# A change to a kernel

A Trainium2 kernel in Tile for eight cores. Each change is traced through the code before it is run; then its result is given, and at the end why.

## The inputs

From the reference program:

~~~python
D_MODEL = 1024
BATCH = 1
SEQ = 512
DEPTH = 1
MEM_LEN = 256
MIX_WIDTH = 768
N_BRANCHES = 3
RNN_BLOCKS = 8
RNN_BLOCK = MIX_WIDTH // RNN_BLOCKS
RNN_CONV = 4
LRU_C = 8.0
GLA_HEADS = 4
GLA_DK = MIX_WIDTH // 2 // GLA_HEADS
GLA_DV = MIX_WIDTH // GLA_HEADS
GLA_LOW_RANK = 16
GLA_NORMALIZER = 16.0
GLA_CHUNK = 64
MEM_HEADS = 4
MEM_HEAD_DIM = MIX_WIDTH // MEM_HEADS
D_FF = 3 * D_MODEL
FFN_CONV = 3
EPS = 1e-6
IN_SPLITS = (MIX_WIDTH, GLA_HEADS * GLA_DK, GLA_HEADS * GLA_DK, GLA_HEADS * GLA_DV,
             GLA_HEADS * GLA_DV, GLA_LOW_RANK, MEM_HEADS * MEM_HEAD_DIM, N_BRANCHES * D_MODEL)
N_IN = sum(IN_SPLITS)
kernel_name = "hybrid_rglru_gla_memxattn_convffn"
~~~

The reference program's inputs, by name, type and shape, before any split over the cores:

~~~text
x: bfloat16 [1, 512, 1024]
mem: bfloat16 [1, 256, 1024]
norm_mix: bfloat16 [1, 1024]
w_in: bfloat16 [1, 1024, 6928]
rnn_conv_w: bfloat16 [1, 4, 768]
rnn_conv_b: bfloat16 [1, 768]
rg_w_a: bfloat16 [1, 8, 96, 96]
rg_b_a: bfloat16 [1, 8, 96]
rg_w_x: bfloat16 [1, 8, 96, 96]
rg_b_x: bfloat16 [1, 8, 96]
rg_lambda: bfloat16 [1, 768]
gla_w_decay: bfloat16 [1, 16, 384]
gla_b_decay: bfloat16 [1, 384]
gla_norm: bfloat16 [1, 768]
mem_norm: bfloat16 [1, 1024]
w_mem_kv: bfloat16 [1, 1024, 1536]
w_branch: bfloat16 [1, 3, 768, 1024]
w_out: bfloat16 [1, 1024, 1024]
norm_ffn: bfloat16 [1, 1024]
w_up: bfloat16 [1, 1024, 6144]
ffn_conv_w: bfloat16 [1, 3, 6144]
ffn_conv_b: bfloat16 [1, 6144]
w_down: bfloat16 [1, 3072, 1024]
final_norm: bfloat16 [1024]
~~~

## The kernel

This version passes the check below.

~~~python
import concourse.bass as bass
import concourse.tile as tile
from concourse import mybir
BF = mybir.dt.bfloat16
F32 = mybir.dt.float32
A = mybir.AluOpType
ACT = mybir.ActivationFunctionType
ALL8 = ("core_a", "core_b", "hbm")
EPS = 1e-6
ET = mybir.EngineType
NLE = "natural_log_exp_and_others"
EXPO = "exp_and_others"
GELU = "gelu_apprx_tanh_and_others"
def input_shard_spec():
    return {
        "rnn_conv_w": (None, None, ALL8),
        "rnn_conv_b": (None, ALL8),
        "rg_w_a": (None, ALL8, None, None),
        "rg_b_a": (None, ALL8, None),
        "rg_w_x": (None, ALL8, None, None),
        "rg_b_x": (None, ALL8, None),
        "rg_lambda": (None, ALL8),
        "gla_w_decay": (None, None, ("core_a", "core_b")),
        "gla_b_decay": (None, ("core_a", "core_b")),
        "gla_norm": (None, ALL8),
        "w_branch": (None, None, None, ALL8),
        "w_out": (None, None, ALL8),
        "norm_ffn": (None, ALL8),
        "w_down": (None, None, ALL8),
        "final_norm": (ALL8,),
    }
def kernel(tc, ins, outs):
    nc = tc.nc
    out = outs[0]
    x = ins["x"]
    mem = ins["mem"]
    w_in = ins["w_in"]
    w_kv = ins["w_mem_kv"]
    w_up = ins["w_up"]
    sp, act, dve, pool, pe = nc.sync, nc.scalar, nc.vector, nc.gpsimd, nc.tensor
    pid_s = sp.partition_id()
    pid_a = act.partition_id()
    pid_g = pool.partition_id()
    half_off = (pe.partition_id() % 2) * 256
    half2 = (dve.partition_id() % 2) * 2
    with (
        tc.sbuf_pool(name="w", bufs=1) as wp,
        tc.psum_pool(name="ps", bufs=8) as pp,
    ):
        def T(shape, dt, name, tag=None, bufs=None):
            kw = {}
            if tag:
                kw["tag"] = tag
            if bufs:
                kw["bufs"] = bufs
            return wp.tile(shape, dt, name=name, **kw)
        def PS(name):
            return pp.tile([128, 512], F32, name=name, tag="mm")
        ga = T([96, 8, 512], BF, "ga")
        gb = T([96, 8, 512], BF, "gb")
        gc = T([96, 8, 2, 256], BF, "gc")
        gm = [T([128, 8, 128], BF, f"gm{q}") for q in range(4)]
        gx = [T([128, 8, 130], BF, f"gx{q}") for q in range(4)]
        gact = [[T([128, 8, 256], BF, f"gact{s}{j}") for j in range(3)] for s in range(2)]
        gy = [T([128, 8, 130], BF, f"gy{q}") for q in range(4)]
        recv = [ga, gb, gc, *gm, *gx, *gact[0], *gact[1], *gy]
        with (
            tc.collective(
                replica_groups=[list(range(8))],
                shared_outs=[t[:] for t in recv],
                sems=len(recv),
            ) as cc,
            tc.manual_schedule(engines={ET.PE, ET.Activation, ET.DVE, ET.Pool, ET.SP}),
        ):
            sem_of = {id(t): s for t, s in zip(recv, cc.sems)}
            def gather(dst, src):
                s = sem_of[id(dst)]
                pat = "R p f -> S p R f" if len(dst.shape) == 3 else "R p a f -> S p R a f"
                inc = cc.remote_dma_broadcast_einops(dst[:], src, remote_sem=s, repeat=pat)
                cc.wait_inc(s, inc, acquire=[dst[:]])
            nrow = T([16, 128], BF, "nrow")
            act.dma_start(out=nrow[0:8, :], in_=ins["norm_mix"][0].rearrange("(k p) -> k p", p=128))
            act.dma_start(out=nrow[8:16, :], in_=ins["mem_norm"][0].rearrange("(k p) -> k p", p=128))
            act.preload_act_table_set(NLE)
            ident = T([128, 128], BF, "ident")
            pool.memset(ident[:], 0.0)
            pool.affine_select(out=ident[:], in_=ident[:], compare_op=A.not_equal, fill=1.0, base=0,
                               pattern=[[-1, 128]], channel_multiplier=1)
            ones = T([128, 128], BF, "ones")
            dve.memset(ones[:], 1.0)
            cst = T([128, 4], F32, "cst")
            dve.memset(cst[:, 0:1], EPS)
            dve.memset(cst[:, 1:2], 1.0)
            dve.memset(cst[:, 2:3], 1e-30)
            dve.memset(cst[:, 3:4], -1.3862943611198906)
            c_eps, c_one, c_tiny, c_lnq = (cst[:, i:i + 1] for i in range(4))
            mhalf = T([128, 2], F32, "mhalf")
            dve.memset(mhalf[:], -0.5)
            rmask = T([96, 8, 64], F32, "rmask", tag="tR")
            dve.memset(rmask[:], 1.0)
            dve.memset(rmask[:, :, 0:1], 0.0)
            zz = T([112, 3 + 512], BF, "zz")
            dve.memset(zz[0:96, 0:3], 0.0)
            def pload(shape, dt, name, src, sub=None):
                t = T(shape, dt, name)
                pool.dma_start(out=t[:] if sub is None else sub(t), in_=src)
                return t
            prow = T([10, 96], BF, "prow")
            pool.dma_start(out=prow[0:4, :], in_=ins["rnn_conv_w"][0])
            pool.dma_start(out=prow[4:5, :], in_=ins["gla_b_decay"][:, :])
            pool.dma_start(out=prow[5:6, :], in_=ins["rnn_conv_b"][:, :])
            pool.dma_start(out=prow[6:7, :], in_=ins["rg_lambda"][:, :])
            pool.dma_start(out=prow[7:8, :], in_=ins["rg_b_a"][0])
            pool.dma_start(out=prow[8:9, :], in_=ins["rg_b_x"][0])
            pool.dma_start(out=prow[9:10, :], in_=ins["gla_norm"][:, :])
            wdec = pload([112, 96], BF, "wdec", ins["gla_w_decay"][0], lambda t: t[96:112, :])
            rga = pload([96, 96], BF, "rga", ins["rg_w_a"][0, 0])
            rgx = pload([96, 96], BF, "rgx", ins["rg_w_x"][0, 0])
            nffn_f = pload([128, 1], F32, "nffn_f", ins["norm_ffn"][0].unsqueeze(1))
            fcw_f = T([128, 2, 3, 3], F32, "fcw_f")
            fcb_f = T([128, 2, 3], F32, "fcb_f")
            par_n = T([128, 16], F32, "par_n")
            par_c = T([96, 10], F32, "par_c")
            nmix_f, nmem_f = par_n[:, 0:8], par_n[:, 8:16]
            rcw_f, bdec_f, rcb_f, rlam_f, rba_f, rbx_f, gln_f = (
                par_c[:, a:b] for a, b in ((0, 4), (4, 5), (5, 6), (6, 7), (7, 8), (8, 9), (9, 10)))
            xt = T([128, 4, 1024], BF, "xt", tag="tA")
            for j in range(4):
                sp.dma_start(out=xt[:, j, :], in_=x[0, j * 128:(j + 1) * 128, :])
            memt = T([128, 2, 1024], BF, "memt", tag="tG")
            def kcols(src, c0, n):
                return src[0, :, bass.ds(c0, n)].rearrange("(k p) n -> p k n", p=128)
            def wcols(name, src, c0, n):
                t = T([128, 8, n], BF, name)
                sp.dma_start(out=t[:], in_=kcols(src, c0, n))
                return t
            head = pid_s // 2
            other = pid_s + 1 - 2 * (pid_s % 2)
            wrd = T([128, 8, 112], BF, "wrd")
            sp.dma_start(out=wrd[:, :, 0:96], in_=kcols(w_in, pid_s * 96, 96))
            sp.dma_start(out=wrd[:, :, 96:112], in_=w_in[0, :, 3072:3088].rearrange("(k p) n -> p k n", p=128))
            wqkv = T([128, 8, 384], BF, "wqkv", tag="tQ")
            for i, c0 in enumerate((head * 96 + 1152, head * 96 + 768, pid_s * 96 + 1536, other * 96 + 1536)):
                sp.dma_start(out=wqkv[:, :, i * 96:(i + 1) * 96], in_=kcols(w_in, c0, 96))
                if i == 1:
                    for j in range(2):
                        sp.dma_start(out=memt[:, j, :], in_=mem[0, j * 128:(j + 1) * 128, :])
            wk, wq, wv = wqkv[:, :, 0:96], wqkv[:, :, 96:192], wqkv[:, :, 192:384]
            wg = wcols("wg", w_in, pid_s * 96 + 2304, 96)
            wkv = T([128, 8, 2, 192], BF, "wkv", tag="tW")
            for e in range(2):
                sp.dma_start(out=wkv[:, :, e, :], in_=kcols(w_kv, head * 192 + 768 * e, 192))
            wmq = wcols("wmq", w_in, head * 192 + 3088, 192)
            wgt = [wcols(f"wgt{n}", w_in, pid_s * 128 + (3856 + 1024 * n), 128) for n in range(3)]
            wb = T([96, 3, 8, 128], BF, "wb")
            for n in (0, 1, 2):
                sp.dma_start(out=wb[:, n], in_=ins["w_branch"][0, n].rearrange("(r p) d -> p r d", p=96))
            xc = T([128, 4, 128], BF, "xc")
            sp.dma_start(out=xc[:], in_=x[0, :, bass.ds(pid_s * 128, 128)].rearrange("(j p) d -> p j d", p=128))
            wo = T([128, 8, 128], BF, "wo")
            sp.dma_start(out=wo[:], in_=ins["w_out"][0].rearrange("(k p) d -> p k d", p=128))
            wu = T([128, 8, 2, 384], BF, "wu")
            sp.dma_start(out=wu[:, :, 0, :], in_=kcols(w_up, pid_s * 384, 384))
            junk_a = T([128, 1024], BF, "junk_a")
            junk_v = T([128, 1024], BF, "junk_v", tag="tJ")
            def stat(eng, src, j, ssq):
                if eng is act:
                    act.activation(junk_a[:], src[:, j, :], ACT.Square, accum_out=ssq[:, j:j + 1])
                else:
                    dve.scalar_tensor_tensor(junk_v[:], src[:, j, :], 1.0, src[:, j, :], A.mult, A.mult,
                                             accum_out=ssq[:, j:j + 1])
            def rstd_small(rst, ssq):
                act.activation(rst, ssq, ACT.Ln, bias=c_eps, scale=1.0 / 1024)
                act.activation(rst, rst, ACT.Exp, scale=-0.5)
            def scaled(eng, dst, src, sc):
                if eng is act:
                    act.mul(dst, src, sc)
                else:
                    dve.tensor_scalar(dst, src, sc, None, A.mult)
            hT = T([128, 8, 512], BF, "hT", tag="tB")
            ssqx = T([128, 4], F32, "ssqx")
            rstx = T([128, 4], F32, "rstx")
            ones_f = T([128, 128], F32, "ones_f")
            dve.memset(ones_f[:], 1.0)
            def warm(n):
                ps = PS("warm")
                for _ in range(n):
                    pe.matmul(ps[:], ones[:], ones[:].unsqueeze(1).to_broadcast([128, 4, 128]), start=True, stop=True)
            warm(6)
            stat(act, xt, 0, ssqx)
            stat(dve, xt, 1, ssqx)
            for hx in range(2):
                banks = [PS(f"trx{hx}{b}") for b in range(4)]
                for jj in range(2):
                    j = 2 * hx + jj
                    for k in range(8):
                        c0 = (k % 2) * 256 + jj * 128
                        pe.matmul(banks[k // 2][:, c0:c0 + 128], xt[:, j, k * 128:(k + 1) * 128], ident[:],
                                  start=True, stop=True)
                    if j == 0:
                        ps_par = PS("ps_par")
                        pe.matmul(ps_par[:, 0:16], nrow[:], ident[0:16, 0:16], start=True, stop=True)
                        act.copy(par_n[:], ps_par[:, 0:16])
                for k in range(8):
                    scaled(act if k // 2 % 2 == 0 else dve, hT[:, k, hx * 256:(hx + 1) * 256],
                           banks[k // 2][:, (k % 2) * 256:(k % 2 + 1) * 256], nmix_f[:, k:k + 1])
            stat(act, xt, 2, ssqx)
            stat(dve, xt, 3, ssqx)
            rstd_small(rstx[:], ssqx[:])
            dgx = T([128, 4, 128], F32, "dgx", tag="dg")
            for j in range(4):
                scaled(dve if j % 2 == 0 else act, dgx[:, j, :], ident[:], rstx[:, j:j + 1])
            KORD = (0, 2, 1, 3, 4, 6, 5, 7)
            def mm8(ps, m, w, k0=0, k1=8):
                for i in range(k0, k1):
                    k = KORD[i]
                    pe.matmul(ps[0:m, :], w(k), hT[:, k, :], start=(i == 0), stop=(i == 7))
            def proj_T(w, m, name):
                ps = PS(name)
                mm8(ps, m, w)
                return ps
            ps_rd = proj_T(lambda k: wrd[:, k, :], 112, "ps_rd")
            ps_k = PS("ps_k")
            mm8(ps_k, 96, lambda k: wk[:, k, :], 0, 6)
            ps_pc = PS("ps_pc")
            pe.matmul(ps_pc[0:96, 0:10], prow[:], ident[0:10, 0:10], start=True, stop=True)
            act.copy(par_c[:], ps_pc[0:96, 0:10])
            ps_bc = PS("ps_bc")
            for j in range(4):
                pe.matmul(ps_bc[:, j * 128:(j + 1) * 128], ones_f[:], dgx[:, j, :], start=True, stop=True)
            mm8(ps_k, 96, lambda k: wk[:, k, :], 6, 8)
            ps_q = PS("ps_q")
            mm8(ps_q, 96, lambda k: wq[:, k, :], 0, 4)
            rbc = T([128, 512], F32, "rbc")
            act.copy(rbc[:], ps_bc[:])
            ssqm = T([128, 2], F32, "ssqm")
            rstm = T([128, 2], F32, "rstm")
            stat(dve, memt, 0, ssqm)
            dve.tensor_tensor(zz[:, 3:515], ps_rd[0:112, :], rbc[0:112, :], A.mult)
            stat(dve, memt, 1, ssqm)
            rdiag = T([96, 4, 96], BF, "rdiag")
            for k in range(4):
                pool.tensor_scalar(rdiag[:, k, :], ident[0:96, 0:96], rcw_f[:, k:k + 1], None, A.mult)
            hb = T([96, 2], F32, "hb")
            pool.tensor_scalar(hb[:, 0:1], rba_f, 0.5, None, A.mult)
            pool.tensor_scalar(hb[:, 1:2], rbx_f, 0.5, None, A.mult)
            gn4 = T([96, 1], F32, "gn4")
            pool.tensor_scalar(gn4[:], gln_f, 0.25, None, A.mult)
            mask = T([128, 128], BF, "mask")
            pool.memset(mask[:], 1.0)
            pool.affine_select(out=mask[:], in_=mask[:], compare_op=A.is_ge, fill=0.0, base=0,
                               pattern=[[1, 128]], channel_multiplier=-1)
            pool.memset(mask[0:64, 64:128], 0.0)
            for gv in range(2):
                pool.dma_start(out=fcw_f[:, gv], in_=ins["ffn_conv_w"][0, :, bass.ds(pid_g * 384 + 3072 * gv, 384)].rearrange("k (p j) -> p k j", j=3))
                pool.dma_start(out=fcb_f[:, gv, :], in_=ins["ffn_conv_b"][0, bass.ds(pid_g * 384 + 3072 * gv, 384)].rearrange("(p j) -> p j", j=3))
            fnb = pload([128, 128], F32, "fnb", ins["final_norm"][:].partition_broadcast(128))
            ps_dec = PS("ps_dec")
            pe.matmul(ps_dec[0:96, :], wdec[96:112, :], zz[96:112, 3:515], start=True, stop=True)
            ps_xr = PS("ps_xr")
            for k in range(4):
                pe.matmul(ps_xr[0:96, :], rdiag[:, k, :], zz[0:96, k:k + 512], start=(k == 0), stop=(k == 3))
            ab = T([96, 512], F32, "ab", tag="tC")
            lsm = T([96, 512], F32, "lsm", tag="tD")
            gcum = T([96, 512], F32, "gcum", tag="tE")
            kb = T([96, 512], F32, "kb", tag="kq", bufs=2)
            qb = T([96, 512], F32, "qb", tag="kq", bufs=2)
            lam = T([96, 2], F32, "lam")
            act.activation(lam[:, 0:1], rlam_f, ACT.Abs)
            act.activation(lam[:, 0:1], lam[:, 0:1], ACT.Exp, scale=-1.0)
            act.activation(lam[:, 0:1], lam[:, 0:1], ACT.Ln, bias=c_one[0:96])
            act.activation(ab[:], ps_dec[0:96, :], ACT.Abs, bias=bdec_f)
            act.activation(ab[:], ab[:], ACT.Exp, scale=-1.0)
            act.activation(ab[:], ab[:], ACT.Ln, bias=c_one[0:96])
            rstd_small(rstm[:], ssqm[:])
            act.preload_act_table_set(EXPO)
            dgm = T([128, 2, 128], F32, "dgm", tag="dg")
            for j in range(2):
                pool.tensor_scalar(dgm[:, j, :], ident[:], rstm[:, j:j + 1], None, A.mult)
            dve.tensor_scalar(lsm[:], ps_dec[0:96, :], bdec_f, 0.0, A.add, A.min)
            xr = T([96, 512], BF, "xr")
            dve.tensor_scalar(xr[:], ps_xr[0:96, :], rcb_f, None, A.add)
            dve.tensor_scalar(lam[:, 1:2], rlam_f, 0.0, 4.0, A.min, A.mult)
            dve.scalar_tensor_tensor(lam[:, 1:2], lam[:, 0:1], -4.0, lam[:, 1:2], A.mult, A.add)
            dve.tensor_tensor(lsm[:], lsm[:], ab[:], A.subtract)
            dve.tensor_tensor_scan(gcum[:], rmask[:].rearrange("p a b -> p (a b)"), lsm[:], 0.0, A.mult, A.add)
            dve.tensor_tensor(kb[:], ps_k[0:96, :], rbc[0:96, :], A.mult)
            mm8(ps_q, 96, lambda k: wq[:, k, :], 4, 8)
            ps_ra, ps_rx = PS("ps_ra"), PS("ps_rx")
            pe.matmul(ps_ra[0:96, :], rga[:], xr[:], start=True, stop=True)
            pe.matmul(ps_rx[0:96, :], rgx[:], xr[:], start=True, stop=True)
            ep = T([96, 512], F32, "ep")
            en = T([96, 512], F32, "en", tag="tF")
            act.activation(en[:], gcum[:], ACT.Exp, scale=-1.0 / 16)
            act.activation(ep[:], gcum[:], ACT.Exp, scale=1.0 / 16)
            ke = T([96, 512], BF, "ke")
            qe = T([96, 512], BF, "qe")
            dve.tensor_tensor(ke[:], kb[:], en[:], A.mult)
            dve.scalar_tensor_tensor(qb[:], ps_q[0:96, :], 96.0 ** -0.5, rbc[0:96, :], A.mult, A.mult)
            dve.tensor_tensor(qe[:], qb[:], ep[:], A.mult)
            vt = T([128, 4, 192], BF, "vt")
            def v_step(h2):
                ps = PS(f"ps_v{h2}")
                for jj in range(2):
                    j = 2 * h2 + jj
                    for k in range(8):
                        pe.matmul(ps[:, jj * 192:(jj + 1) * 192], hT[:, k, j * 128:(j + 1) * 128],
                                  wv[:, k, :], start=(k == 0), stop=(k == 7))
                for jj in range(2):
                    j = 2 * h2 + jj
                    act.mul(vt[:, j, :], ps[:, jj * 192:(jj + 1) * 192], rstx[:, j:j + 1])
            thr = T([96, 512], F32, "thr", tag="tU")
            thi = T([96, 512], F32, "thi")
            aa = T([96, 512], F32, "aa", tag="tF")
            ta = T([96, 512], F32, "ta", tag="tV")
            act.activation(thr[:], ps_ra[0:96, :], ACT.Tanh, bias=hb[:, 0:1], scale=0.5)
            act.activation(thi[:], ps_rx[0:96, :], ACT.Tanh, bias=hb[:, 1:2], scale=0.5)
            pool.tensor_scalar(thi[:], thi[:], 1.0, None, A.add)
            pool.tensor_tensor(thi[:], thi[:], xr[:], A.mult)
            v_step(0)
            v_step(1)
            mT = T([128, 8, 256], BF, "mT", tag="tM")
            for kk in range(4):
                ps = PS(f"trm{kk}")
                for e in range(2):
                    for j in range(2):
                        pe.matmul(ps[:, e * 256 + j * 128:e * 256 + (j + 1) * 128],
                                  memt[:, j, (2 * kk + e) * 128:(2 * kk + e + 1) * 128], ident[:], start=True, stop=True)
                for e in range(2):
                    k = 2 * kk + e
                    scaled(act if kk % 2 == 0 else dve, mT[:, k, :], ps[:, e * 256:(e + 1) * 256], nmem_f[:, k:k + 1])
            ps_kt = PS("ps_kt")
            for j in range(4):
                pe.matmul(ps_kt[:, j * 96:(j + 1) * 96], ke[:, j * 128:(j + 1) * 128], ident[0:96, 0:96],
                          start=True, stop=True)
            ket = T([128, 4, 96], BF, "ket")
            dve.tensor_copy(ket[:].rearrange("p a b -> p (a b)"), ps_kt[:, 0:384])
            ps_sc = PS("ps_sc")
            for j in range(4):
                s = slice(j * 128, (j + 1) * 128)
                pe.matmul(ps_sc[:, s], ke[:, s], qe[:, s], start=True, stop=True)
            scT = T([128, 4, 128], BF, "scT")
            dve.tensor_tensor(scT[:], ps_sc[:].rearrange("p (a b) -> p a b", a=4),
                              mask[:].unsqueeze(1).to_broadcast([128, 4, 128]), A.mult)
            act.activation(ta[:], thr[:], ACT.Tanh, bias=lam[:, 1:2], scale=lam[:, 1:2])
            st = T([96, 7, 192], BF, "st", tag="tS1")
            tst = [None]
            ps_g = proj_T(lambda k: wg[:, k, :], 96, "ps_g")
            pks = {}
            for grp in ((0, 2), (1, 3), (4, 6), (5,)):
                pk = PS(f"ps_kv{grp[0]}")
                for i, c in enumerate(grp):
                    r = (c % 2) * 64
                    pks[c] = pk[0:96, i * 192:(i + 1) * 192]
                    pe.matmul(pks[c], ket[r:r + 64, c // 2, :], vt[r:r + 64, c // 2, :], start=True, stop=True)
            act.activation(aa[:], thr[:], ACT.Exp, bias=lam[:, 1:2], scale=lam[:, 1:2])
            zg = T([96, 512], F32, "zg", tag="kq", bufs=2)
            thg = T([96, 512], F32, "thg", tag="tE")
            dve.tensor_tensor(zg[:], ps_g[0:96, :], rbc[0:96, :], A.mult)
            act.activation(thg[:], zg[:], ACT.Tanh, scale=0.5)
            l2 = T([96, 512], F32, "l2", tag="tC")
            act.preload_act_table_set(NLE)
            act.activation(l2[:], ta[:], ACT.Ln, bias=c_one[0:96], scale=-1.0)
            act.activation(ta[:], ta[:], ACT.Ln, bias=c_tiny[0:96], scale=-2.0)
            ps_bm = PS("ps_bm")
            for j in range(2):
                pe.matmul(ps_bm[0:96, j * 128:(j + 1) * 128], ones_f[:, 0:96], dgm[:, j, :], start=True, stop=True)
            rbm = T([96, 256], F32, "rbm")
            for c in range(7):
                if c == 4:
                    dve.tensor_copy(rbm[:], ps_bm[0:96, 0:256])
                if c == 6:
                    dve.tensor_tensor(ta[:], ta[:], l2[:], A.subtract)
                tn = T([96, 192], F32, f"tst{c}", tag="tst", bufs=3)
                if c == 0:
                    dve.tensor_copy(tn[:], pks[c])
                else:
                    dve.scalar_tensor_tensor(tn[:], tst[0][:], ep[:, c * 64 - 1:c * 64], pks[c], A.mult, A.add)
                if c < 5:
                    pool.tensor_scalar(st[:, c, :], tn[:], ep[:, c * 64 + 63:c * 64 + 64], None, A.mult)
                else:
                    act.mul(st[:, c, :], tn[:], ep[:, c * 64 + 63:c * 64 + 64])
                tst[0] = tn
            pool.tensor_scalar(thg[:], thg[:], 1.0, None, A.add)
            pool.tensor_tensor(thg[:], thg[:], zg[:], A.mult)
            ps_mk = PS("ps_mk")
            for e in range(2):
                for k in range(8):
                    pe.matmul(ps_mk[0:96, e * 256:(e + 1) * 256], wkv[:, k, 0, e * 96:(e + 1) * 96], mT[:, k, :],
                              start=(k == 0), stop=(k == 7))
            act.activation(ta[:], ta[:], ACT.Exp, bias=c_lnq[0:96], scale=0.5)
            mkT = T([96, 2, 256], BF, "mkT")
            dve.tensor_tensor(mkT[:], ps_mk[0:96, :].rearrange("p (a b) -> p a b", a=2),
                              rbm[:].unsqueeze(1).to_broadcast([96, 2, 256]), A.mult)
            mqT = T([96, 2, 256], BF, "mqT")
            ps_mq = PS("ps_mq")
            for e in range(2):
                for k in range(8):
                    pe.matmul(ps_mq[0:96, e * 256:(e + 1) * 256], wmq[:, k, e * 96:(e + 1) * 96],
                              hT[:, k, bass.ds(half_off, 256)], start=(k == 0), stop=(k == 7))
            dve.tensor_copy(mqT[:].rearrange("p a b -> p (a b)"), ps_mq[0:96, :])
            po = [PS("ps_o0"), PS("ps_o1")]
            for hf in range(2):
                for j in range(4):
                    s = slice(j * 128, (j + 1) * 128)
                    pe.matmul(po[hf][0:96, s], vt[:, j, hf * 96:(hf + 1) * 96], scT[:, j, :], start=(j == 0), stop=False)
                    for c in (2 * j, 2 * j + 1):
                        if c == 0:
                            continue
                        sc = slice(c * 64, (c + 1) * 64)
                        pe.matmul(po[hf][0:96, sc], st[:, c - 1, hf * 96:(hf + 1) * 96], qe[:, sc],
                                  start=False, stop=(c == 7))
            sq = T([96, 2, 512], BF, "sq", tag="tS0")
            for hf in range(2):
                act.activation(sq[:, hf, :], po[hf][0:96, :], ACT.Square)
            rown = T([128, 4], F32, "rown")
            SC = 192.0 ** -0.5
            dve.tensor_scalar(rown[:, 0:2], rstx[:, bass.ds(half2, 2)], SC, None, A.mult)
            dve.tensor_scalar(rown[:, 2:4], rown[:, 0:2], -1.0, None, A.mult)
            ps_s = PS("ps_s")
            for t in range(2):
                for e in range(2):
                    pe.matmul(ps_s[:, t * 256:(t + 1) * 256], mqT[:, e, t * 128:(t + 1) * 128], mkT[:, e, :],
                              start=(e == 0), stop=(e == 1))
            ps_ss = PS("ps_ss")
            for hf in range(2):
                pe.matmul(ps_ss[0:96, :], ones[0:96, 0:96], sq[:, hf, :], start=(hf == 0), stop=(hf == 1))
            mx = T([128, 2], F32, "mx")
            sm = T([128, 2], F32, "sm")
            dve.tensor_tensor(thi[:], thi[:], ta[:], A.mult)
            dve.reduce_max(mx[:], ps_s[:].rearrange("p (a b) -> p a b", a=2), axis=mybir.AxisListType.X)
            dve.tensor_tensor(mx[:], mx[:], rown[:, 2:4], A.mult)
            oa = T([96, 512], BF, "oa")
            dve.tensor_tensor_scan(oa[:], aa[:], thi[:], 0.0, A.mult, A.add)
            gather(ga, oa[:])
            pr = T([128, 2, 256], F32, "pr", tag="tJ")
            prb = T([128, 2, 256], BF, "prb")
            for t in range(2):
                act.activation(pr[:, t, :], ps_s[:, t * 256:(t + 1) * 256], ACT.Exp, bias=mx[:, t:t + 1],
                               scale=rown[:, t:t + 1], accum_out=sm[:, t:t + 1])
            ro = T([96, 512], F32, "ro", tag="tD")
            act.activation(ro[:], ps_ss[0:96, :], ACT.Ln, bias=c_eps[0:96], scale=1.0 / 192)
            act.activation(ro[:], ro[:], ACT.Exp, scale=-0.5)
            dve.reciprocal(sm[:], sm[:])
            for t in range(2):
                dve.tensor_scalar(prb[:, t, :], pr[:, t, :], sm[:, t:t + 1], 0.5, A.mult, A.mult)
            thn = T([128, 3, 512], BF, "thn", tag="tG")
            mv = T([128, 2, 192], BF, "mv")
            ps_mv = [PS(f"ps_mv{e}") for e in range(2)]
            def mv_step(e):
                for k in range(8):
                    pe.matmul(ps_mv[e][:, 0:192], mT[:, k, e * 128:(e + 1) * 128], wkv[:, k, 1, :],
                              start=(k == 0), stop=(k == 7))
                act.mul(mv[:, e, :], ps_mv[e][:, 0:192], rstm[:, e:e + 1])
            dve.scalar_tensor_tensor(thg[:], po[0][0:96, :], gn4[:], thg[:], A.mult, A.mult)
            def gate_mm(n):
                return proj_T(lambda k: wgt[n][:, k, :], 128, f"ps_gt{n}")
            def gate_ev(n, ps):
                zt = T([128, 512], F32, f"zt{n}", tag="kq", bufs=2)
                dve.tensor_tensor(zt[:], ps[:], rbc[:], A.mult)
                act.activation(thn[:, n, :], zt[:], ACT.Tanh, scale=0.5)
            gps = gate_mm(0)
            mv_step(0)
            ps_pt = PS("ps_pt")
            for m_ in range(2):
                for t in range(2):
                    pe.matmul(ps_pt[:, m_ * 256 + t * 128:m_ * 256 + (t + 1) * 128], prb[:, t, m_ * 128:(m_ + 1) * 128],
                              ident[:], start=True, stop=True)
            pT = T([128, 2, 256], BF, "pT")
            dve.tensor_copy(pT[:].rearrange("p a b -> p (a b)"), ps_pt[:])
            mv_step(1)
            ob = T([96, 512], BF, "ob")
            dve.tensor_tensor(ob[:], thg[:], ro[:], A.mult)
            gather(gb, ob[:])
            ps_oc = PS("ps_oc")
            for e in range(2):
                for m_ in range(2):
                    pe.matmul(ps_oc[0:96, e * 256:(e + 1) * 256], mv[:, m_, e * 96:(e + 1) * 96], pT[:, m_, :],
                              start=(m_ == 0), stop=(m_ == 1))
            oc = T([96, 2, 256], BF, "oc")
            dve.tensor_copy(oc[:].rearrange("p a b -> p (a b)"), ps_oc[0:96, :])
            gather(gc, oc[:])
            fdiag = T([128, 2, 2, 3, 128], BF, "fdiag", tag="tQ")
            for gv in range(2):
                for k in range(3):
                    pool.tensor_scalar(fdiag[:, gv, 1, k, :], ident[:], fcw_f[:, gv, k, 2:3], None, A.mult)
            act.preload_act_table_set(GELU)
            gate_ev(0, gps)
            act.dma_start(out=wu[:, :, 1, :], in_=kcols(w_up, pid_a * 384 + 3072, 384))
            gate_ev(1, gate_mm(1))
            gate_ev(2, gate_mm(2))
            for gv in range(2):
                for k in range(3):
                    dve.tensor_scalar(fdiag[:, gv, 0, k, :], ident[:], fcw_f[:, gv, k, 1:2], None, A.mult)
            mg = [T([128, 128], BF, f"mg{q}") for q in range(4)]
            tms = [T([128, 3, 128], BF, f"tm{q}", tag=f"tS{q % 2}") for q in range(4)]
            def proj_step(q, mid=None):
                tl = slice(q * 128, (q + 1) * 128)
                tm = tms[q]
                ps = [PS(f"ps_p{q}{i}") for i in range(2)]
                for n in range(3):
                    for r in range(8):
                        if n == 1 and r == 4 and mid is not None:
                            mid()
                        if n == 2:
                            rhs = gc[:, 2 * (r // 2) + q // 2, r % 2, (q % 2) * 128:(q % 2 + 1) * 128]
                        else:
                            rhs = (ga, gb)[n][:, r, tl]
                        pe.matmul(ps[n // 2][:, (n % 2) * 128:(n % 2 + 1) * 128], wb[:, n, r, :], rhs,
                                  start=(r == 0), stop=(r == 7))
                dve.scalar_tensor_tensor(tm[:, 0:2, :], thn[:, 0:2, tl], 1.0,
                                         ps[0][:, 0:256].rearrange("p (a b) -> p a b", a=2), A.add, A.mult)
                dve.tensor_tensor(tm[:, 0, :], tm[:, 0, :], tm[:, 1, :], A.add)
                dve.scalar_tensor_tensor(tm[:, 2, :], thn[:, 2, tl], 1.0, ps[1][:, 0:128], A.add, A.mult)
                dve.tensor_tensor(mg[q][:], tm[:, 0, :], tm[:, 2, :], A.add)
                gather(gm[q], mg[q][:])
            def put_hilo(dst, v):
                n = v.shape[-1]
                dve.tensor_copy(dst[:, 0:n], v)
                dve.tensor_tensor(dst[:, n:2 * n], v, dst[:, 0:n], A.subtract)
            x2b = [T([128, 256], BF, f"x2b{s}") for s in range(2)]
            xs = [T([128, 130], BF, f"xs{q}") for q in range(4)]
            sqx = [T([128, 128], BF, f"sqx{q}") for q in range(4)]
            wps = {}
            def wout_mm(q):
                ps = wps[q] = PS(f"ps_wo{q}")
                pe.matmul(ps[:, 0:128], xc[:, q, :], ident[:], start=True, stop=False)
                for k in range(8):
                    pe.matmul(ps[:, 0:128], wo[:, k, :], gm[q][:, k, :], start=False, stop=(k == 7))
                act.activation(sqx[q][:], ps[:, 0:128], ACT.Square)
            def wout_ev(q):
                dve.tensor_scalar(xs[q][:, 0:128], wps[q][:, 0:128], nffn_f[:], None, A.mult)
            def wout_x2(q):
                act.copy(x2b[q // 2][:, (q % 2) * 128:(q % 2 + 1) * 128], wps[q][:, 0:128])
            def wout_st(q):
                pst = PS(f"ps_st{q}")
                pe.matmul(pst[:, 0:1], sqx[q][:], ones[:, 0:1], start=True, stop=True)
                put_hilo(xs[q][:, 128:130], pst[:, 0:1])
                gather(gx[q], xs[q][:])
            rbf = T([128, 2, 256], F32, "rbf", tag="tR")
            def rbf_stat(s):
                rs = T([128, 2], F32, f"rs2{s}")
                for t in range(2):
                    dve.reduce_sum(rs[:, t:t + 1], gx[2 * s + t][:, :, 128:130], axis=mybir.AxisListType.XY)
                dve.tensor_scalar(rs[:], rs[:], 1.0 / 1024, EPS, A.mult, A.add)
                pool.tensor_tensor(rs[:], rs[:], mhalf[:], A.pow)
                return rs
            def rbf_dg(s, rs):
                dg = T([128, 2, 128], BF, f"dgf{s}", tag="dgf")
                for t in range(2):
                    dve.tensor_scalar(dg[:, t, :], ident[:], rs[:, t:t + 1], None, A.mult)
                return dg
            def rbf_bc(s, dg):
                psb = PS(f"ps_bc{s}")
                for t in range(2):
                    pe.matmul(psb[:, t * 128:(t + 1) * 128], ones[:], dg[:, t, :], start=True, stop=True)
                act.copy(rbf[:, s, :], psb[:, 0:256])
            ub = T([128, 2, 3, 2 + 512], BF, "ub", tag="tA")
            dve.memset(ub[:, :, :, 0:2], 0.0)
            def up_half(ps, s, j, c, mid=None):
                for gv in range(2):
                    for k in range(8):
                        if gv == 1 and k == 2 and mid is not None:
                            mid()
                        pe.matmul(ps[:, gv * 256 + c * 128:gv * 256 + (c + 1) * 128], wu[:, k, gv, j::3],
                                  gx[2 * s + c][:, k, 0:128], start=(k == 0), stop=(k == 7))
            def up_mm(s, j, mid=None):
                ps = PS(f"ps_u{s}{j}")
                up_half(ps, s, j, 0)
                up_half(ps, s, j, 1, mid)
                return ps
            def up_ev(s, j, ps):
                dve.tensor_tensor(ub[:, :, j, 2 + 256 * s:258 + 256 * s], ps[:].rearrange("p (a b) -> p a b", a=2),
                                  rbf[:, s, :].unsqueeze(1).to_broadcast([128, 2, 256]), A.mult)
            def up_conv(s, j):
                gl = T([128, 256], BF, f"gl{s}{j}", tag="gl", bufs=3)
                av = T([128, 256], BF, f"av{s}{j}", tag="av", bufs=3)
                def u(gv, k):
                    return ub[:, gv, j, 256 * s + k:256 * s + k + 256]
                if j > 0:
                    pc = [PS(f"ps_c{s}{j}{gv}") for gv in range(2)]
                    for gv in range(2):
                        for k in range(3):
                            pe.matmul(pc[gv][:, 0:256], fdiag[:, gv, j - 1, k, :], u(gv, k), start=(k == 0), stop=(k == 2))
                    act.activation(gl[:], pc[0][:, 0:256], ACT.Gelu_apprx_tanh, bias=fcb_f[:, 0, j:j + 1])
                    dve.scalar_tensor_tensor(av[:], pc[1][:, 0:256], fcb_f[:, 1, j:j + 1], gl[:], A.add, A.mult)
                    return av
                else:
                    cvt = T([128, 2, 256], F32, f"cv{s}{j}", tag=("tU", "tV")[s])
                    cv = [cvt[:, gv, :] for gv in range(2)]
                    for gv in range(2):
                        act.activation(cv[gv], u(gv, 2), ACT.Identity, bias=fcb_f[:, gv, j:j + 1],
                                       scale=fcw_f[:, gv, 2, j:j + 1])
                    for k in (1, 0):
                        for gv in range(2):
                            dve.scalar_tensor_tensor(cv[gv], u(gv, k), fcw_f[:, gv, k, j:j + 1], cv[gv], A.mult, A.add)
                    act.activation(gl[:], cv[0], ACT.Gelu_apprx_tanh)
                    def fin():
                        dve.tensor_tensor(av[:], cv[1], gl[:], A.mult)
                        send(s, j, av)
                    return fin
            def send(s, j, av):
                gather(gact[s][j], av[:])
            yq = T([128, 4], F32, "yq")
            ys = [T([128, 130], BF, f"ys{q}") for q in range(4)]
            def down_mm(s, mid=None):
                psd = [PS(f"ps_d{s}{t}") for t in range(2)]
                for t in range(2):
                    pe.matmul(psd[t][:, 0:128], x2b[s][:, t * 128:(t + 1) * 128], ident[:], start=True, stop=False)
                for i in range(6):
                    if i == 2 and mid is not None:
                        mid()
                    for j, t in ((i // 2, i % 2) if s == 0 else (i % 3, i // 3),):
                        for r in range(8):
                            pe.matmul(psd[t][:, 0:128], gact[s][j][:, r, t * 128:(t + 1) * 128], wd[:, r, j, :], start=False,
                                      stop=(j == 2 and r == 7))
                for t in range(2):
                    q = 2 * s + t
                    act.activation(junk_a[:, 0:128], psd[t][:, 0:128], ACT.Square, accum_out=yq[:, q:q + 1])
                    dve.tensor_tensor(ys[q][:, 0:128], psd[t][:, 0:128], fnb[:], A.mult)
                    put_hilo(ys[q][:, 128:130], yq[:, q:q + 1])
                    gather(gy[q], ys[q][:])
            ot4 = T([128, 4, 8, 128], BF, "ot4", tag="tB")
            rsf = T([128, 4], F32, "rsf")
            def out_red(q):
                dve.reduce_sum(rsf[:, q:q + 1], gy[q][:, :, 128:130], axis=mybir.AxisListType.XY)
            def out_rstd(q0, n):
                r = rsf[:, q0:q0 + n]
                act.activation(r, r, ACT.Ln, bias=c_eps, scale=1.0 / 1024)
                act.activation(r, r, ACT.Exp, scale=-0.5)
            def out_fin(q):
                dve.tensor_scalar(ot4[:, q], gy[q][:, :, 0:128], rsf[:, q:q + 1], None, A.mult)
                sp.dma_start(out=out[0, q * 128:(q + 1) * 128, :], in_=ot4[:, q].rearrange("p r d -> p (r d)"))
            for q in range(3):
                proj_step(q)
            wout_mm(0)
            wout_ev(0)
            proj_step(3, lambda: wout_st(0))
            wout_x2(0)
            wout_mm(1)
            wout_ev(1)
            wout_mm(2)
            wout_st(1)
            wout_ev(2)
            wout_x2(1)
            pss = PS("ps_u00")
            up_half(pss, 0, 0, 0, lambda: wout_st(2))
            wout_mm(3)
            wout_ev(3)
            wout_x2(2)
            rs = rbf_stat(0)
            up_half(pss, 0, 0, 1, lambda: wout_st(3))
            dg = rbf_dg(0, rs)
            wout_x2(3)
            ps2 = PS("ps_u01")
            up_half(ps2, 0, 1, 0, lambda: rbf_bc(0, dg))
            up_ev(0, 0, pss)
            up_half(ps2, 0, 1, 1)
            rs = rbf_stat(1)
            up_ev(0, 1, ps2)
            dg = rbf_dg(1, rs)
            fin = up_conv(0, 0)
            wd = T([128, 8, 3, 128], BF, "wd", tag="tW")
            act.dma_start(out=wd[:], in_=ins["w_down"][0].rearrange("(r p j) d -> p r j d", p=128, j=3))
            fin()
            pss = up_mm(0, 2, lambda: (send(0, 1, up_conv(0, 1)), rbf_bc(1, dg)))
            up_ev(0, 2, pss)
            pss = up_mm(1, 0, lambda: send(0, 2, up_conv(0, 2)))
            up_ev(1, 0, pss)
            pss = up_mm(1, 1)
            up_ev(1, 1, pss)
            fin = up_conv(1, 0)
            fin()
            pss = up_mm(1, 2)
            up_ev(1, 2, pss)
            send(1, 1, up_conv(1, 1))
            def last_conv():
                send(1, 2, up_conv(1, 2))
                act.preload_act_table_set(NLE)
            down_mm(0, last_conv)
            down_mm(1)
            out_red(0)
            out_red(1)
            out_rstd(0, 2)
            out_fin(0)
            out_fin(1)
            for q in (2, 3):
                out_red(q)
                out_rstd(q, 1)
                out_fin(q)
~~~

## The check

Each version is built for the chip and then run in the instruction-level simulator with its race detector on. The run must end, and the outputs must be finite and agree with the reference within bounds. A version can fail by a data race, a semaphore race, a deadlock, NaN or inf, wrong values, a read of memory that it has not written, or a refusal by the build. The simulator fills memory that was never written with NaN and refuses most reads of bytes that still belong to an earlier tile. Tile gives a tile its slot at its first write; tiles of one tag take their slots in the order in which the code first writes them, while other ready work may be reordered; a deadlock over slots is found when the kernel is built.

## Change 1, to the kernel above

~~~diff
--- before.py
+++ after.py
@@ -514,10 +514,6 @@
                 dve.scalar_tensor_tensor(tm[:, 2, :], thn[:, 2, tl], 1.0, ps[1][:, 0:128], A.add, A.mult)
                 dve.tensor_tensor(mg[q][:], tm[:, 0, :], tm[:, 2, :], A.add)
                 gather(gm[q], mg[q][:])
-            def put_hilo(dst, v):
-                n = v.shape[-1]
-                dve.tensor_copy(dst[:, 0:n], v)
-                dve.tensor_tensor(dst[:, n:2 * n], v, dst[:, 0:n], A.subtract)
             x2b = [T([128, 256], BF, f"x2b{s}") for s in range(2)]
             xs = [T([128, 130], BF, f"xs{q}") for q in range(4)]
             sqx = [T([128, 128], BF, f"sqx{q}") for q in range(4)]
@@ -535,13 +531,13 @@
             def wout_st(q):
                 pst = PS(f"ps_st{q}")
                 pe.matmul(pst[:, 0:1], sqx[q][:], ones[:, 0:1], start=True, stop=True)
-                put_hilo(xs[q][:, 128:130], pst[:, 0:1])
+                dve.tensor_copy(xs[q][:, 128:130].bitcast(F32), pst[:, 0:1])
                 gather(gx[q], xs[q][:])
             rbf = T([128, 2, 256], F32, "rbf", tag="tR")
             def rbf_stat(s):
                 rs = T([128, 2], F32, f"rs2{s}")
                 for t in range(2):
-                    dve.reduce_sum(rs[:, t:t + 1], gx[2 * s + t][:, :, 128:130], axis=mybir.AxisListType.XY)
+                    dve.reduce_sum(rs[:, t:t + 1], gx[2 * s + t][:, :, 128:130].bitcast(F32), axis=mybir.AxisListType.XY)
                 dve.tensor_scalar(rs[:], rs[:], 1.0 / 1024, EPS, A.mult, A.add)
                 pool.tensor_tensor(rs[:], rs[:], mhalf[:], A.pow)
                 return rs
@@ -601,7 +597,6 @@
                     return fin
             def send(s, j, av):
                 gather(gact[s][j], av[:])
-            yq = T([128, 4], F32, "yq")
             ys = [T([128, 130], BF, f"ys{q}") for q in range(4)]
             def down_mm(s, mid=None):
                 psd = [PS(f"ps_d{s}{t}") for t in range(2)]
@@ -616,14 +611,18 @@
                                       stop=(j == 2 and r == 7))
                 for t in range(2):
                     q = 2 * s + t
-                    act.activation(junk_a[:, 0:128], psd[t][:, 0:128], ACT.Square, accum_out=yq[:, q:q + 1])
+                    act.activation(junk_a[:, 0:128], psd[t][:, 0:128], ACT.Square,
+                                   accum_out=ys[q][:, 128:130].bitcast(F32))
                     dve.tensor_tensor(ys[q][:, 0:128], psd[t][:, 0:128], fnb[:], A.mult)
-                    put_hilo(ys[q][:, 128:130], yq[:, q:q + 1])
                     gather(gy[q], ys[q][:])
+                    if q == 2:
+                        out_red(0)
+                        out_red(1)
+                        out_rstd(0, 2)
             ot4 = T([128, 4, 8, 128], BF, "ot4", tag="tB")
             rsf = T([128, 4], F32, "rsf")
             def out_red(q):
-                dve.reduce_sum(rsf[:, q:q + 1], gy[q][:, :, 128:130], axis=mybir.AxisListType.XY)
+                dve.reduce_sum(rsf[:, q:q + 1], gy[q][:, :, 128:130].bitcast(F32), axis=mybir.AxisListType.XY)
             def out_rstd(q0, n):
                 r = rsf[:, q0:q0 + n]
                 act.activation(r, r, ACT.Ln, bias=c_eps, scale=1.0 / 1024)
@@ -679,9 +678,6 @@
                 act.preload_act_table_set(NLE)
             down_mm(0, last_conv)
             down_mm(1)
-            out_red(0)
-            out_red(1)
-            out_rstd(0, 2)
             out_fin(0)
             out_fin(1)
             for q in (2, 3):
~~~

### Trace

1. The diff, hunk by hunk.
   - Hunk 1 deletes `put_hilo`.
   - Hunk 2 has `wout_st` write `xs[q][:, 128:130].bitcast(F32)` from `pst[:, 0:1]` with one DVE copy. `rbf_stat` reads `gx[..][:, :, 128:130].bitcast(F32)`.
   - Hunk 3 deletes the `yq` tile.
   - Hunk 4 has the ACT Square in `down_mm` accumulate straight into `ys[q][:, 128:130].bitcast(F32)`. At `q == 2` it issues `out_red(0)`, `out_red(1)` and `out_rstd(0, 2)`. `out_red` reads `gy` through a bitcast.
   - Hunk 5 deletes those three calls after `down_mm(1)`.
   - Apart from the tag that goes with `yq`, no pool tag, semaphore or collective buffer shape changes.

2. Leftover names. `put_hilo` had two callers, in `wout_st` and `down_mm`, and both are rewritten. `yq` was used only by the Square and its `put_hilo`. `out_red`, `out_rstd` and `rsf` are defined below `down_mm`'s body, but they are looked up when it is called. `down_mm(0, last_conv)` and `down_mm(1)` come after those definitions, and `q == 2` occurs only with s = 1, t = 0. The names resolve.

3. Shape and alignment of the bitcast. `xs[q]` and `ys[q]` are [128, 130] bf16, so a row is 260 bytes. Elements 128 and 129 are bytes 256 to 259, which is one fp32 at a multiple of 4. The gathered tiles are [128, 8, 130], so block r has its word at 260r + 256: 256 for r = 0, 1296 for r = 4, 2076 for r = 7, each divisible by 4. The stride is 65 fp32 words. The Trainium skill's SBUF page asks that an operand start at a multiple of its element size. Tile bases are padded to coarser units than 4 bytes, so the rule holds. The view becomes [128, 1] on the sending side and [128, 8, 1] on the receiving side.

4. Does the byte image survive transport? `gather` broadcasts `xs[q][:]` as bf16 into `gx[q]`, also bf16, with pattern `"R p f -> S p R f"`. Both dtypes agree, so there is no cast and the two halves of the fp32 word remain adjacent, in f = 128 and 129. A low half can have the bit pattern of a bf16 NaN. The compute readers of those columns are `reduce_sum` in fp32, while `up_half` takes `[:, k, 0:128]` and `out_fin` takes `[:, :, 0:128]`. No arithmetic reads a half word as bf16. Whether the simulator inspects a copied bf16 stream for NaN is not shown, so this remains a residual doubt.

5. Values. `put_hilo` sent a rounded high part and a remainder, and the receivers added 16 numbers per partition. Now 8 fp32 numbers are added by `reduce_sum` with `axis=XY` over [8, 1], into fp32 `rs[:, t:t+1]` or `rsf[:, q:q+1]`. The sum is the same quantity, slightly more exact. The divisor 1024 is 8 cores times 128 columns and still fits. Neither the copy nor the reduction accumulates in low precision.

6. Written before being sent? For `xs[q]`, `wout_ev(q)` writes columns 0:128 and `wout_st(q)` the last two. For q = 0, the order is `wout_ev(0)`, then `proj_step(3, ...)` calling `wout_st(0)`. For q = 3, `wout_ev(3)` precedes the callback in `up_half(pss, 0, 0, 1, ...)`. For `ys[q]`, DVE writes 0:128 and ACT's accumulator writes 128:130, disjoint bytes. `gather(gy[q], ys[q][:])` reads all 260 bytes, and so depends on both engines. Previously the final write came from DVE after ACT; now the transfer itself needs ACT's completion. Tile tracks read-after-write from tile access and emits the semaphore; the bitcast still addresses `ys[q]`. That closes the race question for the new writer.

7. Is the accumulator target legal? The earlier target `yq[:, q:q+1]` was an uninitialised fp32 [128, 1] SBUF slice, so the output overwrites rather than adds to old bytes. The new target is also fp32 [128, 1] in SBUF. The DVE copy goes from PSUM to SBUF, so the PSUM narrow-write rule is not involved.

8. PSUM banks. `psd[t]` is read by ACT Square and by DVE `tensor_tensor` in one bank. Could they collide now that DVE no longer waits for the Square through `yq`? The Trainium skill's PSUM page says such simultaneous reads collide. Tile serializes any same-bank pair of two engines within a tensor, and both accesses are to `psd[t]`, so the ordering does not hinge on `yq`.

9. Early reductions and deadlock. In `down_mm(1)` at t = 0, DVE issues `ys[2]`, the gather for `gy[2]` follows, and then DVE waits for `gy[0]` and `gy[1]`. Every core issues those two gathers in `down_mm(0)`, before any work of `down_mm(1)`. The waited transfers depend on nothing behind the wait, so no cycle of cores forms. Afterwards `ys[3]` proceeds. Each `gy[q]` has its own semaphore through `sem_of`.

10. ACT order. `last_conv` in `down_mm(0)` has already run its GELU and preloaded NLE. The queue then reads Square(q=2), Ln, Exp, Square(q=3). Square under NLE is used at the kernel's start, in `stat(act, xt, 0, ssqx)`, with the same preload active. `rsf[:, 0:2]` is written by both `out_red` calls before Ln reads it, and `out_fin(0)` and `out_fin(1)` come later. `psd[1]` is only held longer, and no new bank is requested after it.

11. Weighing. No certain fault appears. The riskiest access is the fp32 word carried inside a bf16 tile, read by `gx[2 * s + t][:, :, 128:130].bitcast(F32)`. It is closed by the 260-byte row and the equal-dtype gather of `xs[q][:]`. What remains is whether the builder accepts a bitcast of a strided slice, or the simulator objects to NaN-like halves in a transfer. The printed lines show neither, so the forecast is a pass.

Verdict before the run: it passes the check (chance of passing: 77 in 100).

### Result

The version produced NaN or inf.

~~~text
concourse.bass_interp.WorkerFailure: Worker process crashed during simulation: 1 (exit code 1), 3 (exit code 1), 6 (exit code 1), 7 (exit code 1)
Worker 1 raised bass_rust.NonfiniteError: xs1_761 has 2 nan elements, 0.01201923076923077%
(The other workers' errors are in this exception's `raised`, and on stderr.)
~~~

## Trying a fix

Worker 1 reports 2 NaN elements in xs1_761; 2 of 128 x 130 = 16640 is the printed 0.0120 percent, so the tile was judged as bf16. The rewritten copy in `wout_st` stores an fp32 sum over elements 128 and 129. Its low half is arbitrary mantissa bits, and some partitions hold a bf16 NaN pattern: the doubt that step 4 left open. The likely reader is `gather(gx[q], xs[q][:])`, which takes all 130 elements. `ys` to `gy` makes the same slip. A repair must give the transport an fp32 type. Declaring both ends as 65 fp32 words does so; the halves of `put_hilo` would undo the change. Each payload word then has a finite bf16 value as its upper half, which holds the fp32 exponent, so it is finite too. Payload accesses need bf16 views.

~~~diff
--- before.py
+++ after.py
@@ -61,7 +61,7 @@
         gc = T([96, 8, 2, 256], BF, "gc")
         gm = [T([128, 8, 128], BF, f"gm{q}") for q in range(4)]
-        gx = [T([128, 8, 130], BF, f"gx{q}") for q in range(4)]
+        gx = [T([128, 8, 65], F32, f"gx{q}") for q in range(4)]
         gact = [[T([128, 8, 256], BF, f"gact{s}{j}") for j in range(3)] for s in range(2)]
-        gy = [T([128, 8, 130], BF, f"gy{q}") for q in range(4)]
+        gy = [T([128, 8, 65], F32, f"gy{q}") for q in range(4)]
         recv = [ga, gb, gc, *gm, *gx, *gact[0], *gact[1], *gy]
         with (
@@ -516,5 +516,5 @@
                 gather(gm[q], mg[q][:])
             x2b = [T([128, 256], BF, f"x2b{s}") for s in range(2)]
-            xs = [T([128, 130], BF, f"xs{q}") for q in range(4)]
+            xs = [T([128, 65], F32, f"xs{q}") for q in range(4)]
             sqx = [T([128, 128], BF, f"sqx{q}") for q in range(4)]
             wps = {}
@@ -526,5 +526,5 @@
                 act.activation(sqx[q][:], ps[:, 0:128], ACT.Square)
             def wout_ev(q):
-                dve.tensor_scalar(xs[q][:, 0:128], wps[q][:, 0:128], nffn_f[:], None, A.mult)
+                dve.tensor_scalar(xs[q][:, 0:64].bitcast(BF), wps[q][:, 0:128], nffn_f[:], None, A.mult)
             def wout_x2(q):
                 act.copy(x2b[q // 2][:, (q % 2) * 128:(q % 2 + 1) * 128], wps[q][:, 0:128])
@@ -532,5 +532,5 @@
                 pst = PS(f"ps_st{q}")
                 pe.matmul(pst[:, 0:1], sqx[q][:], ones[:, 0:1], start=True, stop=True)
-                dve.tensor_copy(xs[q][:, 128:130].bitcast(F32), pst[:, 0:1])
+                dve.tensor_copy(xs[q][:, 64:65], pst[:, 0:1])
                 gather(gx[q], xs[q][:])
             rbf = T([128, 2, 256], F32, "rbf", tag="tR")
@@ -538,5 +538,5 @@
                 rs = T([128, 2], F32, f"rs2{s}")
                 for t in range(2):
-                    dve.reduce_sum(rs[:, t:t + 1], gx[2 * s + t][:, :, 128:130].bitcast(F32), axis=mybir.AxisListType.XY)
+                    dve.reduce_sum(rs[:, t:t + 1], gx[2 * s + t][:, :, 64:65], axis=mybir.AxisListType.XY)
                 dve.tensor_scalar(rs[:], rs[:], 1.0 / 1024, EPS, A.mult, A.add)
                 pool.tensor_tensor(rs[:], rs[:], mhalf[:], A.pow)
@@ -560,5 +560,5 @@
                             mid()
                         pe.matmul(ps[:, gv * 256 + c * 128:gv * 256 + (c + 1) * 128], wu[:, k, gv, j::3],
-                                  gx[2 * s + c][:, k, 0:128], start=(k == 0), stop=(k == 7))
+                                  gx[2 * s + c][:, k, 0:64].bitcast(BF), start=(k == 0), stop=(k == 7))
             def up_mm(s, j, mid=None):
                 ps = PS(f"ps_u{s}{j}")
@@ -598,5 +598,5 @@
             def send(s, j, av):
                 gather(gact[s][j], av[:])
-            ys = [T([128, 130], BF, f"ys{q}") for q in range(4)]
+            ys = [T([128, 65], F32, f"ys{q}") for q in range(4)]
             def down_mm(s, mid=None):
                 psd = [PS(f"ps_d{s}{t}") for t in range(2)]
@@ -613,6 +613,6 @@
                     q = 2 * s + t
                     act.activation(junk_a[:, 0:128], psd[t][:, 0:128], ACT.Square,
-                                   accum_out=ys[q][:, 128:130].bitcast(F32))
-                    dve.tensor_tensor(ys[q][:, 0:128], psd[t][:, 0:128], fnb[:], A.mult)
+                                   accum_out=ys[q][:, 64:65])
+                    dve.tensor_tensor(ys[q][:, 0:64].bitcast(BF), psd[t][:, 0:128], fnb[:], A.mult)
                     gather(gy[q], ys[q][:])
                     if q == 2:
@@ -623,5 +623,5 @@
             rsf = T([128, 4], F32, "rsf")
             def out_red(q):
-                dve.reduce_sum(rsf[:, q:q + 1], gy[q][:, :, 128:130].bitcast(F32), axis=mybir.AxisListType.XY)
+                dve.reduce_sum(rsf[:, q:q + 1], gy[q][:, :, 64:65], axis=mybir.AxisListType.XY)
             def out_rstd(q0, n):
                 r = rsf[:, q0:q0 + n]
@@ -629,5 +629,5 @@
                 act.activation(r, r, ACT.Exp, scale=-0.5)
             def out_fin(q):
-                dve.tensor_scalar(ot4[:, q], gy[q][:, :, 0:128], rsf[:, q:q + 1], None, A.mult)
+                dve.tensor_scalar(ot4[:, q], gy[q][:, :, 0:64].bitcast(BF), rsf[:, q:q + 1], None, A.mult)
                 sp.dma_start(out=out[0, q * 128:(q + 1) * 128, :], in_=ot4[:, q].rearrange("p r d -> p (r d)"))
             for q in range(3):
~~~

Both collectives now carry finite fp32 words, and no access takes half of a statistic as bf16. A row stays 260 bytes, so space, offsets and semaphore counts are unchanged. The new risks are the bitcast of strided slices, especially the matmul operand in `up_half`, and fp32 tiles among the shared outputs. The early reductions, which the first fault may have hidden, wait only for sends issued earlier. The risks look smaller than the evidence for the cure. Chance of passing: 86 in 100.

The patched version passed the check.

The run confirms that fp32 tiles pass the check; it does not show which access was scanned, and the patched version was not run on a chip. "A repair must give the transport an fp32 type" is too strong: an integer type has no NaN either. The patch moves the same bytes and only quiets the check. It gives up no part of the change. The `ys` and `gy` hunks were not tested alone.

## Why change 1 failed

The deciding rule is a finiteness scan of each operand read, in the dtype of the view it is read through; here that is bf16, since `gather(gx[q], xs[q][:])` reads the tile without a bitcast, and the percentage in the message fits it. Before the change `put_hilo` protected these columns: both of its results were rounded to bf16, so each element was a finite number.

A low half is NaN as bf16 in 2 × 127 of 65536 patterns, about 1 in 258.

On a chip the same-dtype copy moves the bytes unchanged and every reader of those columns reads fp32, so only the checker objects (not run).

The trace in hindsight. Step 4 stops short. It had the mechanism in hand: "A low half can have the bit pattern of a bf16 NaN". It then reasoned that no arithmetic reads a half word as bf16 and left the simulator's check as "a residual doubt". It never estimated how often the pattern occurs.

The check lists "NaN or inf" as a failure of its own, beside "wrong values". With that, a count over the printed shapes shows the risk: eight tiles (`xs` and `ys`, four each) of 128 words on eight cores give 8192 low halves, and if their bits are spread evenly, at about 1 in 258 some 32 would be NaN. A pass would have needed the checker to look away from all of them.

Step 11 makes the error by closing the riskiest access with "the 260-byte row and the equal-dtype gather". Those settle the address and the absence of a cast, not finiteness under `BF`. The counts of numbers added in step 5, 16 before and 8 after, hold.

To carry over. When a change stores fp32 bits in a bf16 tile through a bitcast, check whether the halves are finite as bf16 wherever an instruction or a DMA reads them through a bf16 view, and count how many low halves there are. A carrier declared as fp32 and sent without a bitcast, with only its bf16 columns reached through a bitcast, keeps the low halves out of every bf16 view without changing the bytes, and passes the scan as long as each fp32 word and each bf16 value read is finite.
